# A change to a kernel

A Trainium2 kernel in raw Bass. Each change is traced through the code before it is run; then its result is given, and at the end why.

## The inputs

From the reference program:

~~~python
D_MODEL = 1024
BATCH = 1
SEQ = 1024
DEPTH = 1
D_MIX = D_MODEL
A_GROUPS = 8
A_GROUP_DIM = 64
A_WIDTH = A_GROUPS * A_GROUP_DIM
A_CONV = 3
DN_HEADS = 4
DN_HEAD_DIM = 128
DN_WIDTH = DN_HEADS * DN_HEAD_DIM
DN_CONV = 4
CHUNK = 64
D_FF = 2816
FF_CONV = 3
P_IN = 3 * A_WIDTH + 4 * DN_WIDTH + 2 * DN_HEADS
N_MOD = 6
EPS = 1e-6
kernel_name = "hybrid_shortconv_gdn_convffn_adaln"
_drawn_inputs = setup_inputs
def setup_inputs(seed: int = 0) -> dict:
    key = jax.random.key(seed)
    ks = jax.random.split(key, 20)
    f32 = jnp.float32
    def nrm(k, shape, s):
        return jax.random.normal(k, shape, f32) * s
    def gain(k, shape):
        return 1.0 + 0.02 * jax.random.normal(k, shape, f32)
    dt = jnp.exp(jax.random.uniform(ks[10], (DEPTH, DN_HEADS), f32, math.log(1e-3), math.log(1e-1)))
    return {
        'x': nrm(ks[0], (BATCH, SEQ, D_MODEL), 1.0),
        'c': nrm(ks[1], (BATCH, D_MODEL), 1.0),
        'ada_w': nrm(ks[2], (DEPTH, D_MODEL, N_MOD * D_MODEL), 0.5 * D_MODEL ** -0.5),
        'ada_b': nrm(ks[3], (DEPTH, N_MOD * D_MODEL), 0.02),
        'norm1_w': gain(ks[4], (DEPTH, D_MODEL)),
        'w_in': nrm(ks[5], (DEPTH, D_MODEL, P_IN), D_MODEL ** -0.5),
        'conv_a_w': nrm(ks[6], (DEPTH, A_CONV, A_WIDTH), A_CONV ** -0.5),
        'norm_a_w': gain(ks[7], (DEPTH, A_WIDTH)),
        'conv_qkv_w': nrm(ks[8], (DEPTH, DN_CONV, 3 * DN_WIDTH), DN_CONV ** -0.5),
        'a_log': jnp.log(jax.random.uniform(ks[9], (DEPTH, DN_HEADS), f32, 1.0, 16.0)),
        'dt_bias': dt + jnp.log(-jnp.expm1(-dt)),
        'norm_dn_w': gain(ks[11], (DEPTH, DN_HEAD_DIM)),
        'w_out': nrm(ks[12], (DEPTH, D_MIX, D_MODEL), D_MIX ** -0.5),
        'norm2_w': gain(ks[13], (DEPTH, D_MODEL)),
        'w_up': nrm(ks[14], (DEPTH, D_MODEL, 2 * D_FF), D_MODEL ** -0.5),
        'conv_ff_w': nrm(ks[15], (DEPTH, FF_CONV, 2 * D_FF), FF_CONV ** -0.5),
        'w_down': nrm(ks[16], (DEPTH, D_FF, D_MODEL), D_FF ** -0.5),
        'norm_f_w': gain(ks[17], (D_MODEL,)),
    }
def setup_inputs(seed=0):
    import zlib
    import numpy as np
    out = dict(_drawn_inputs(seed))
    spreads = {}
    factors = {'norm1_w': 6.676,
     'norm_a_w': 8.0,
     'a_log': 3.026,
     'norm_dn_w': 8.0,
     'norm2_w': 8.0,
     'norm_f_w': 2.887}
    for name, (base, spread) in spreads.items():
        noise = np.random.default_rng([zlib.crc32(name.encode()), seed]).standard_normal(out[name].shape)
        drawn = base * np.exp(spread * noise) if base else spread * noise
        out[name] = __import__('jax').numpy.asarray(drawn.astype(out[name].dtype))
    for name, factor in factors.items():
        out[name] = (out[name] * factor).astype(out[name].dtype)
    return out
~~~

## The kernel

This version passes the check below. Parts that the changes do not touch are left out, as marked.

~~~python
import math
from contextlib import ExitStack
import concourse.bass as bass
from concourse import mybir
F32 = mybir.dt.float32
F32R = mybir.dt.float32r
ALU = mybir.AluOpType
ACT = mybir.ActivationFunctionType
AX_X = mybir.AxisListType.X
P = 128
KIB = 1024
BANK = 512
def ds(start, n):
    return bass.ds(start, n)
def build_program(nc, x, c, ada_w, ada_b, norm1_w, w_in, conv_a_w, norm_a_w, conv_qkv_w, a_log,
                  dt_bias, norm_dn_w, w_out, norm2_w, w_up, conv_ff_w, w_down, norm_f_w, out):
    L, D = x.shape[1], x.shape[2]
# ... lines 18 to 20 left out
    NH = a_log.shape[1]
    KT = D // P
    TT = L // P
    AT = AW // P
    FT = DFF // P
    NMOD = ada_b.shape[1] // D
# ... lines 27 to 32 stand in the diff
        base = 16512 + 64
        def sb(name, offset, shape, dt=F32):
            return nc.alloc_sbuf_tensor_at(name, [P] + shape, dt, offset=offset)
# ... lines 36 to 38 left out
        o_w = base + 144 * KIB
# ... lines 40 to 42 left out
        k_t = sb("k_t", o_k, [NH, L])
# ... lines 44 to 46 left out
        cursor = [o_c]
# ... lines 48 to 53 left out
        ident = small("ident", [P])
        ones = small("ones", [P])
        causal = small("causal", [P])
# ... lines 57 to 63 stand in the diff
        col_a = small("col_a", [NA_ROWS])
# ... lines 65 to 81 left out
        beta = small("beta", [TT, NH])
# ... lines 83 to 88 stand in the diff
        rows_a = sb("rows_a", o_w + 24 * KIB, [P])
        rows_b = sb("rows_b", o_w + 24 * KIB + 512, [P])
# ... lines 91 to 114 left out
        pm_a = dn("pm_a", 3)
        pm_b = dn("pm_b", 4)
        lt = dn("lt", 5, 2)
        tm = dn("tm", 7, 2)
        um = dn("um", 9, 2)
# ... lines 120 to 124 left out
        rr = dn("rr", 20)
# ... lines 126 to 131 stand in the diff
                    sb("wo_split_6", o_w + 40 * KIB, [2, 2, D], F32R)]
        osq_room = sb("osq_room", o_w + 32 * KIB, [2, 2, BANK])
# ... lines 134 to 165 left out
        normf_row = sb("normf_row", base + 12 * KIB, [D])
        gate2_row = sb("gate2_row", base + 156 * KIB, [D])
# ... lines 168 to 173 stand in the diff
            return v if width is None else v.rearrange("p (q n) -> p q n", n=width)
        def sem(name):
            return ctx.enter_context(nc.semaphore(name))
        def sems(name, count):
            return [sem(f"{name}{n}") for n in range(count)]
        class s:
# ... lines 180 to 187 left out
            w_lo_done = sem("w_lo_done")
            ada_mm = sem("ada_mm")
# ... lines 190 to 193 left out
            ba_mm = sem("ba_mm")
            tile_mm = sem("tile_mm")
# ... lines 196 to 243 left out
            gates_ready = sem("gates_ready")
# ... lines 245 to 254 left out
            stat_ln = sem("stat_ln")
# ... lines 256 to 261 left out
            k_norm = sem("k_norm")
            conv_step = sem("conv_step")
# ... lines 264 to 267 left out
            dn_p_b = sem("dn_p_b")
# ... lines 269 to 271 left out
            dn_a = sem("dn_a")
# ... lines 273 to 277 left out
            dn_t1_copied = sem("dn_t1_copied")
# ... lines 279 to 285 stand in the diff
            ostat_ln = sem("ostat_ln")
# ... lines 287 to 295 left out
            rows_turned = sem("rows_turned")
# ... lines 297 to 312 stand in the diff
            dn_vn = sem("dn_vn")
# ... lines 314 to 319 left out
        def rows(ap):
# ... lines 321 to 335 left out
        UNITS = 2 * KT
        TH = TT // 2
# ... lines 338 to 342 left out
        def unit(store, part, u):
            half = u // KT
# ... lines 345 to 347 left out
        AX, AC, AB, K, Q, V, Z = range(7)
        NPOS = 7
        W_BASE = [2 * AW, AW, 0, 3 * AW + DNW, 3 * AW, 3 * AW + 2 * DNW, 3 * AW + 3 * DNW]
# ... lines 351 to 356 stand in the diff
        def use(pos, j):
            slot = W_SLOT[pos]
# ... lines 359 to 365 left out
        def slot_free(pos, j):
            before = [p for p in range(pos) if W_SLOT[p] == W_SLOT[pos]]
            if before:
# ... lines 369 to 381 stand in the diff
        def halves(ap, lev):
            b = 1 << lev
            return ap.rearrange("p h (a t n) -> p t (h a) n", t=2, n=b)
        def compact(ap, lev):
            return ap.rearrange("p (a n) -> p a n", n=1 << lev)
# ... lines 387 to 445 left out
        SUM_STEPS = 6
# ... lines 447 to 452 left out
        def _(sp):
# ... lines 454 to 480 left out
            def wait(sem, value):
                sp.wait_ge(sem, value)
                if not isinstance(value, int):
                    sp.sem_inc(s.sp_past_wait, 1)
# ... lines 485 to 511 left out
            sp.wait_ge(s.norm_lo_odd, UNITS // 2)
            sp.wait_ge(s.ba_mm, UNITS)
# ... lines 514 to 519 stand in the diff
                             allow_slow_non_contiguous=True).then_inc(s.rows_moved, 16)
            sp.wait_ge(s.tile_mm, NH * NPOS)
# ... lines 522 to 589 left out
        def _(pool):
            step = [0]
            def built(ins):
                step[0] += 1
                ins.then_inc(s.const_built, 1)
                pool.wait_ge(s.const_built, step[0])
# ... lines 596 to 646 left out
            def proj_round(j, last):
                for pos in range(1, NPOS):
                    proj_lo(pos, j)
                    for b in ADA_AFTER[pos - 1]:
                        ada_block(b, j)
                if not last:
                    proj_lo(AX, j + 1)
# ... lines 654 to 659 stand in the diff
# ... lines 660 to 673 left out
            def yb_lo(hd):
                pool.wait_ge(s.yb_hi, hd + 1)
                pool.tensor_tensor(h[:, :, 1, AT + hd, :], q_t[:, hd, :].rearrange("p (t n) -> p t n", n=P),
                                   h[:, :, 0, AT + hd, :].bitcast(F32), ALU.subtract).then_inc(s.yb_lo, 1)
# ... lines 678 to 694 stand in the diff
# ... lines 695 to 784 left out
        def _(act):
            def wait(sem, value):
                act.wait_ge(sem, value)
                if not isinstance(value, int):
                    act.sem_inc(s.act_past_wait, 1)
# ... lines 790 to 835 left out
            def proj_round(j, last):
                proj_hi(AC, j, j * NPOS)
                wait(s.tile_mm, j * NPOS + 1)
                act.activation(flat(a_t, j), bank(T_BANK[AX], 2), ACT.Copy).then_inc(s.ax_taken, 1)
                proj_hi(AB, j)
                wait(s.cx_ready, j + 1)
                tap(flat(a_t, j), cx[:, :], col_a, C_CA + 2 * AT + j, s.conv_tapped)
                proj_hi(K, j)
                wait(s.ya_raw, j + 1)
                wait(s.q_norm, j)
                squares_of(a_t, j, 0)
                proj_hi(Q, j, j * NPOS + 2)
                wait(s.tile_mm, j * NPOS + 4)
                tap(flat(k_t, j), bank(T_BANK[K], 2), col_b, C_QKV + 3 * 3 * NH + NH + j, s.conv_tapped)
                inverse_norm(3 * j, 1.0 / GROUP, None)
                proj_hi(V, j)
                wait(s.conv_step, 11 * j + 5)
                act.activation(flat(k_t, j), flat(k_t, j), ACT.Silu).then_inc(s.silu_done, 1)
                wait(s.silu_done, 3 * j + 1)
                wait(s.ya_norm, j + 1)
                squares_of(k_t, j, 1)
                wait(s.tile_mm, j * NPOS + 5)
                tap(flat(q_t, j), bank(T_BANK[Q], 2), col_b, C_QKV + 3 * 3 * NH + j, s.conv_tapped)
                proj_hi(Z, j)
                wait(s.conv_step, 11 * j + 8)
                act.activation(flat(q_t, j), flat(q_t, j), ACT.Silu).then_inc(s.silu_done, 1)
                wait(s.tile_mm, j * NPOS + 6)
                tap(flat(v_t, j), bank(T_BANK[V], 2), col_b, C_QKV + 3 * 3 * NH + 2 * NH + j, s.conv_tapped)
# ... lines 864 to 872 stand in the diff
                for half in range(2):
                    act.activation(flat(z_t, j)[:, half * BANK:(half + 1) * BANK], bank(T_BANK[Z] + half),
                                   ACT.Silu).then_inc(s.z_taken[half], 1)
                inverse_norm(3 * j + 2, 1.0, qscale_col)
# ... lines 877 to 882 left out
            def dn_step(n, slot, a, b, c):
# ... lines 884 to 938 left out
# ... lines 939 to 945 stand in the diff
            wait(s.dn_b, TT * B_STEPS)
# ... lines 947 to 1143 left out
        def _(dve):
# ... lines 1145 to 1166 left out
            for n in range(2, 4):
# ... lines 1168 to 1170 left out
                for k in range(1, KT):
# ... lines 1172 to 1178 stand in the diff
            dve.scalar_tensor_tensor(out=scale1[:, :], in0=mod[:, SC1:SC1 + KT], scalar=1.0,
# ... lines 1180 to 1182 left out
            for u in range(UNITS + 2):
# ... lines 1184 to 1194 left out
                if u >= 2 and u % 2:
                    v = u - 2
                    dve.wait_ge(s.norm_hi, v + 1)
                    dve.tensor_tensor(unit(h, 1, v), hf_unit(v), unit(h, 0, v).bitcast(F32),
                                      ALU.subtract).then_inc(s.norm_lo_odd, 1)
            for half in range(2):
# ... lines 1201 to 1207 stand in the diff
            dve.wait_ge(s.gate_rows_in, 32)
            dve.tensor_tensor(ba[:, :, NH:2 * NH], ba[:, :, NH:2 * NH],
                              gate_rows[:, 1:2, :].to_broadcast([P, TT, NH]), ALU.add).then_inc(s.gate_step, 1)
# ... lines 1211 to 1220 left out
            dve.scalar_tensor_tensor(out=g[:, :, :], in0=tmp_g[:, :, :], scalar=-1.0,
                                     in1=gate_rows[:, 0:1, :].to_broadcast([P, TT, NH]), op0=ALU.mult,
                                     op1=ALU.mult).then_inc(s.gate_step, 1)
# ... lines 1224 to 1230 stand in the diff
                dve.scalar_tensor_tensor(out=dst[:, lag:L], in0=src[:, 0:L - lag], scalar=weight,
                                         in1=dst[:, lag:L], op0=ALU.mult, op1=ALU.add).then_inc(done, 1)
            def conv4(j, dst, src, kind):
                col = C_QKV + kind * NH + j
                place = (1, 0, 2)[kind]
                steps = 11 * j + 2 + 3 * place
# ... lines 1237 to 1242 left out
            def squares_lo(store, j, n):
                dve.wait_ge(*((s.ya_raw, j + 1), (s.silu_done, 3 * j + 1), (s.silu_done, 3 * j + 2))[n])
                dve.wait_ge(*((s.q_norm, j), (s.ya_norm, j + 1), (s.k_norm, j + 1))[n])
                dve.tensor_tensor(sq[:, :], flat(store, j), flat(store, j), ALU.mult).then_inc(s.sq_raw, 1)
                dve.wait_ge(s.sq_raw, 3 * j + n + 1)
# ... lines 1248 to 1254 stand in the diff
                dve.wait_ge(s.conv_tapped, 4 * j + 1)
                conv_tap(flat(a_t, j), cx[:, :], col_a[:, ds(C_CA + AT + j, 1)], 1, s.conv_step)
                dve.wait_ge(s.conv_step, 11 * j + 1)
                conv_tap(flat(a_t, j), cx[:, :], col_a[:, ds(C_CA + j, 1)], 2, s.conv_step)
                dve.wait_ge(s.conv_step, 11 * j + 2)
                dve.wait_ge(s.tile_mm, j * NPOS + 3)
                dve.tensor_tensor(flat(a_t, j), bank(T_BANK[AB], 2), flat(a_t, j), ALU.mult).then_inc(s.ya_raw, 1)
                squares_lo(a_t, j, 0)
                conv4(j, flat(k_t, j), bank(T_BANK[K], 2), 1)
                dve.wait_ge(s.stat_rs, 3 * j + 1)
                dve.scalar_tensor_tensor(out=flat(a_t, j), in0=flat(a_t, j), scalar=col_a[:, ds(C_NA + j, 1)],
# ... lines 1266 to 1282 stand in the diff
                                     op1=ALU.mult).then_inc(s.mod_step, 1)
            def by_head(t):
                return t.unsqueeze(2).to_broadcast([P, NH, P])
            def chunk_cols(t, n):
# ... lines 1287 to 1319 stand in the diff
                    dve.wait_ge(s.dn_a, done + step)
                if b:
# ... lines 1322 to 1328 stand in the diff
                    after(A_SUM)
                    dve.tensor_tensor(dec[:, :, :], bank(0, 1, P), by_head(gc[:, :]), ALU.subtract).then_inc(s.dn_a, 1)
# ... lines 1331 to 1350 left out
                if a:
                    after(A_LT0)
                    dve.tensor_tensor(lt[:, slot, :, :], lt[:, slot, :, :], by_head(chunk_cols(beta, n)),
                                      ALU.mult).then_inc(s.dn_a, 1)
# ... lines 1355 to 1368 stand in the diff
                    dve.wait_ge(s.dn_kt, n + 1)
                    wait_reuse(dve, s.dn_o, n - 1)
                    dve.tensor_tensor(att[:, slot, :, :], bank(2, 1, P), dec[:, :, :], ALU.mult).then_inc(s.dn_a, 1)
# ... lines 1372 to 1379 left out
                if a:
                    dve.wait_ge(s.dn_kdec, n + 1)
                    wait_reuse(dve, s.dn_s, n - 1)
                    dve.tensor_tensor(kd[:, slot, :, :], bank(3, 1, P), by_head(kdec[:, :]),
# ... lines 1384 to 1399 stand in the diff
            dn_step(1, 1, True, True, False)
            with dve.Fori(0, TT // 2 - 1) as i:
# ... lines 1402 to 1581 left out
        def _(pe):
# ... lines 1583 to 1615 left out
            for blk in [4, 5, 6, 7, 0, 1, 2, 3, 8, 9, 10, 11, 12, 13, 14, 15]:
                n, cols = blk // 4, slice(blk % 4 * P, (blk % 4 + 1) * P)
# ... lines 1618 to 1623 left out
                for k in range(KT if n == 1 else 1):
# ... lines 1625 to 1631 stand in the diff
                    turn1(u + TURN_BANKS)
                beta_alpha(u)
            pe.wait_ge(s.ba_rows_ready, 2)
# ... lines 1635 to 1641 stand in the diff
# ... lines 1642 to 1645 left out
                for k in range(KT):
# ... lines 1647 to 1656 stand in the diff
                                      h_half(0, k, half), h_half(1, k, half)) for k in range(KT)])
                mm.then_inc(s.tile_mm, 1)
            def statistic(n, weights):
                pe.wait_ge(s.sq_ready, n + 1)
                pe.wait_ge(s.stat_ln, n)
                for half in range(2):
                    cols = slice(half * BANK, (half + 1) * BANK)
# ... lines 1664 to 1666 left out
            def ada_columns(j):
                pe.wait_ge(s.ada_summed, 8 * (j + 1))
                pe.wait_ge(s.mod_taken, j)
# ... lines 1670 to 1676 stand in the diff
                proj_tile(K, j, [(s.cx_ready, j + 1)] * 2)
                statistic(3 * j, group_ones_r)
# ... lines 1679 to 1691 stand in the diff
                if done is not None:
                    mm.then_inc(done, n)
            def level_p(lt_, tm_, p_bank, done):
                heads(bank(p_bank, 1, P), lt_, tm_, done)
            def level_t(lev, um_, pm, t_bank, done):
                first = lambda ap: ap.rearrange("p (a t n) -> p t a n", t=2, n=1 << lev)[:, 0, :, :]
                second = lambda ap: ap.rearrange("p (a t n) -> p t a n", t=2, n=1 << lev)[:, 1, :, :]
                half = P // 2
                dst = bank(t_bank)
                if lev < LEVELS - 1:
                    for hd in range(NH):
                        pe.matmul(dst[:, hd * half:(hd + 1) * half], um_[:, hd, :], first(pm[:, hd, :]),
                                  start=True, stop=True)
                for hd in range(NH):
                    mm = pe.matmul(dst[:, 2 * P + hd * half:2 * P + (hd + 1) * half], pm[:, hd, :],
                                   second(um_[:, hd, :]), start=True, stop=True)
                mm.then_inc(done, 1)
            def level_b(n, slot, index, part):
# ... lines 1710 to 1732 stand in the diff
                    wait_reuse(pe, s.dn_t1_copied, n)
# ... lines 1734 to 1747 left out
                if b:
# ... lines 1749 to 1755 stand in the diff
# ... lines 1756 to 1781 left out
                if c and not (isinstance(n, int) and n == TT + 1):
                    heads(bank(6, 1, P), kd[:, slot, :, :], vn, s.dn_s)
# ... lines 1784 to 1807 stand in the diff
                dn_step(2 * i + 3, 1, True, True, True)
            dn_step(TT, 0, False, True, True)
            dn_step(TT + 1, 1, False, False, True)
            def out_tile(n):
                group, half = n // (2 * TT), n % 2
                tt = n // 2 if group == 0 else ROWS2[n // 2 - TT]
                if n >= 4:
# ... lines 1815 to 1821 stand in the diff
# ... lines 1822 to 1824 left out
                dst = bank(n % 4)
                cols = slice(half * BANK, (half + 1) * BANK)
# ... lines 1827 to 1956 left out
~~~

## The check

Each version is built for the chip and then run in the instruction-level simulator with its race detector on. The run must end, and the outputs must be finite and agree with the reference within bounds. A version can fail by a data race, a semaphore race, a deadlock, NaN or inf, wrong values, a read of memory that it has not written, or a refusal by the build. The simulator fills memory that was never written with NaN and refuses most reads of bytes that still belong to an earlier tile.

## Change 1, to the kernel above

~~~diff
--- before.py
+++ after.py
@@ -27,6 +27,8 @@
     EPS = 1e-6
     GROUP = 64
     LEVELS = 7
+    SUB = 16
+    NB = P // SUB
     assert (L, D, AT, NH, DNW) == (1024, 1024, 4, 4, NH * P) and FT % 2 == 0
     ctx = ExitStack()
     with ctx:
@@ -57,7 +59,9 @@
         group_ones = small("group_ones", [P])
         ones_r = sb("ones_r", o_w + 52 * KIB, [P], F32R)
         group_ones_r = sb("group_ones_r", o_w + 52 * KIB + 4 * P, [P], F32R)
-        level_mask = sb("level_mask", o_w + 52 * KIB, [LEVELS, P])
+        B_LEVELS = list(range(int(math.log2(SUB)), LEVELS))
+        LB = len(B_LEVELS)
+        level_mask = sb("level_mask", o_w + 52 * KIB, [LB + 1, P])
         NA_ROWS = KT * 3 + NMOD * KT + AT + 1 + 3 * AT
         NB_ROWS = 4 * 3 * NH + 2 * FT
         NC_ROWS = 2 * 2 * FT
@@ -83,6 +87,10 @@
         neg_beta = small("neg_beta", [TT, NH])
         tmp_g = sb("tmp_g", o_w + 52 * KIB + 4 * LEVELS * P, [TT, NH])
         tmp_m = sb("tmp_m", o_w + 52 * KIB + 4 * LEVELS * P + 128, [TT, NH])
+        gate_by_head = sb("gate_by_head", cursor[0] - 4 * (TT * NH * 3 + 2 * NH + KT * 2 * NH + TT * 2 * NH),
+                       [2, NH * TT])
+        gate_lanes = sb("gate_lanes", cursor[0] - 4 * (TT * NH * 3 + 2 * NH + KT * 2 * NH), [2, 2, SUB])
+        gate_grid = sb("gate_grid", o_w + 54 * KIB, [2, P])
         gc = small("gc", [NH])
         kdec = small("kdec", [NH])
         cdec = small("cdec", [2, NH])
@@ -126,6 +134,13 @@
         vn = dn("vn", 21)
         st = dn("st", 22)
         vc = dn("vc", 23)
+        KK_ORDER = [0, 1, 3, 2]
+        kk_rows = [sb(f"kk_rows{hd}", o_w + o * KIB, [TT, P]) for hd, o in enumerate((16, 20, 32, 24))]
+        kk_lanes = sb("kk_lanes", o_w + 28 * KIB, [2, SUB, SUB])
+        lower_lanes = sb("lower_lanes", o_w + 30 * KIB, [2, SUB, SUB])
+        inv_lanes = sb("inv_lanes", o_w + 14 * KIB, [2, SUB, SUB])
+        sub_tmp = sb("sub_tmp", o_w + 12 * KIB, [2, SUB * SUB // 4])
+        inv_rows = sb("inv_rows", o_w + 54 * KIB, [NH, TT, SUB])
         h_room = sb("h_room", o_h, [TT, 2, 2, BANK])
         wo_split = [sb("wo_split_0", o_a, [2, 2, D], F32R), sb("wo_split_2", o_w, [2, 2, D], F32R),
                     sb("wo_split_4", o_w + 16 * KIB, [2, 2, D], F32R),
@@ -168,6 +183,9 @@
         junk = sb("junk", base + 124 * KIB, [D])
         act_dram = nc.dram_tensor("act_dram", [FT, P, L], F32).ap()
         gate_dram = nc.dram_tensor("gate_dram", [2, D], F32).ap()
+        grid_dram = nc.dram_tensor("grid_dram", [2, NH * TT, P], F32).ap()
+        kk_dram = nc.dram_tensor("kk_dram", [NH, TT, NB, SUB, SUB], F32).ap()
+        inv_dram = nc.dram_tensor("inv_dram", [NH, TT, NB, SUB, SUB], F32).ap()
         ps = ctx.enter_context(nc.psum_tensor("ps", [P, 8, BANK], F32))
         def bank(n, count=1, width=None):
             v = ps[:, n:n + count, :].rearrange("p b n -> p (b n)")
@@ -279,7 +297,11 @@
             dn_b = sem("dn_b")
             dn_v = sem("dn_v")
             dn_um_copied = sem("dn_um_copied")
-            dn_al = sem("dn_al")
+            dn_um = sem("dn_um")
+            kk_mm = sem("kk_mm")
+            kk_copied = sem("kk_copied")
+            diag_moved = sem("diag_moved")
+            lane_step = sem("lane_step")
             yb_rs_used = sem("yb_rs_used")
             osq_ready = sem("osq_ready")
             ostat_mm = sem("ostat_mm")
@@ -297,16 +319,12 @@
             norm_ms = sem("norm_ms")
             norm_xn = sem("norm_xn")
             ada_acc = sem("ada_acc")
-            ada_first_mm = sem("ada_first_mm")
             mod_step = sem("mod_step")
             ba_rows_ready = sem("ba_rows_ready")
-            ba_turned = sem("ba_turned")
             gate_step = sem("gate_step")
             sq_raw = sem("sq_raw")
             sq_ready = sem("sq_ready")
             mod_taken = sem("mod_taken")
-            dn_p_a = sem("dn_p_a")
-            dn_t_a = sem("dn_t_a")
             dn_t_b = sem("dn_t_b")
             dn_kk = sem("dn_kk")
             dn_s = sem("dn_s")
@@ -351,6 +369,7 @@
         W_SLOT = [0, 1, 2, 0, 1, 2, 1]
         USES = [W_SLOT.count(n) for n in range(WSLOTS)]
         T_BANK = [0, 2, 0, 2, 0, 2, 0]
+        KK_BANK = [4, 6, 4, 6]
         ADA_AFTER = {AX: [0], AC: [1], AB: [2], K: [3], Q: [4, 5], V: [6, 7]}
         def ada_columns_of(b):
             return ada_sum[:, b, :] if b < 6 else ada_raw[:, b % 2, 0, :]
@@ -369,13 +388,17 @@
                 return nth(before[-1], j)
             last = max(p for p in range(NPOS) if W_SLOT[p] == W_SLOT[pos])
             return nth(last, j) - NPOS if pos == AX else j * NPOS
-        A_LEVELS = [1]
-        B_LEVELS = list(range(2, LEVELS))
-        LA, LB = len(A_LEVELS), len(B_LEVELS)
-        (A_DIAG, A_SUM, A_DIFF, A_MIN, A_KDIFF, A_MASK, A_LT0, A_LT, A_M0, A_UM, A_ATT, A_KD,
-         A_CDEC) = range(1, 14)
+        (A_DIAG, A_SUM, A_DIFF, A_MIN, A_KDIFF, A_MASK, A_LT0, A_LT, A_ATT, A_KD, A_CDEC) = range(1, 12)
         A_STEPS = A_CDEC
         B_STEPS = 3 * LB - 1
+        (L_GRID, L_TAKEN, L_DIFF, L_MASKED, L_EXP, L_SCALED, L_CLEAR, L_IDENT, L_LOWER) = range(1, 10)
+        L_DONE = L_LOWER + 2 * (SUB - 1)
+        (M_GRID, M_GATES) = (16, 32)
+        M_KK_OUT = M_GATES + 16 * NH * NB
+        M_KK_IN = M_KK_OUT + 16
+        M_INV_OUT = M_KK_IN + 16
+        M_INV_FIRST = M_INV_OUT + 16
+        M_INV_REST = M_INV_FIRST + 16 * NH
         def wait_reuse(engine, sem, value):
             if not (isinstance(value, int) and value <= 0):
                 engine.wait_ge(sem, value)
@@ -514,6 +537,30 @@
             with sp.Fori(0, NH - 1) as j:
                 projection_loads(j, False)
             projection_loads(NH - 1, True)
+            sp.wait_ge(s.lane_step, L_TAKEN)
+            sp.dma_start(grid_dram.rearrange("a r n -> r a n"), gate_grid[0:NH * TT, :, :]).then_inc(s.diag_moved, 16)
+            sp.wait_ge(s.diag_moved, M_GRID)
+            sp.dma_start(gate_lanes[:, :, :, :], grid_dram.rearrange("a (m r) (b i) -> (r b) a m i", m=2, i=SUB)
+                         ).then_inc(s.diag_moved, 16)
+            for index, hd in enumerate(KK_ORDER):
+                sp.wait_ge(s.kk_copied, index + 1)
+                for b in range(NB):
+                    sp.dma_start(kk_dram[hd, :, b, :, :].rearrange("n r c -> r n c"),
+                                 kk_rows[hd][b * SUB:(b + 1) * SUB, :, b * SUB:(b + 1) * SUB]
+                                 ).then_inc(s.diag_moved, 16)
+            sp.wait_ge(s.diag_moved, M_KK_OUT)
+            sp.wait_ge(s.w_lo_done, NH * NPOS)
+            sp.dma_start(kk_lanes[:, :, :, :].rearrange("p m r c -> p m (r c)"),
+                         kk_dram.rearrange("(m h) n b r c -> (h n b) m (r c)", m=2)).then_inc(s.diag_moved, 16)
+            sp.wait_ge(s.lane_step, L_DONE)
+            sp.dma_start(inv_dram.rearrange("(m h) n b r c -> (h n b) m (r c)", m=2),
+                         inv_lanes[:, :, :, :].rearrange("p m r c -> p m (r c)")).then_inc(s.diag_moved, 16)
+            sp.wait_ge(s.diag_moved, M_INV_OUT)
+            inv_v = inv_dram.rearrange("h n b c i -> (b c) h n i")
+            sp.dma_start(inv_rows[:, :, 0, :], inv_v[:, :, 0, :]).then_inc(s.diag_moved, 16)
+            sp.wait_ge(s.diag_moved, M_INV_FIRST)
+            for hd in range(NH):
+                sp.dma_start(inv_rows[:, hd, 1:TT, :], inv_v[:, hd, 1:TT, :]).then_inc(s.diag_moved, 16)
             sp.wait_ge(s.mod_taken, NH)
             for n, column in enumerate((GT1, GT2)):
                 sp.dma_start(gate_dram[n].rearrange("(k p) -> p k", p=P), mod[:, column:column + KT],
@@ -654,6 +701,10 @@
             with pool.Fori(0, NH - 1) as j:
                 proj_round(j, False)
             proj_round(NH - 1, True)
+            pool.wait_ge(s.lane_step, L_DIFF)
+            pool.affine_select(out=lower_lanes[:, :, :, :], in_=lower_lanes[:, :, :, :], compare_op=ALU.is_ge,
+                               fill=-30000.0, base=-1, pattern=[[0, 2], [-1, SUB], [1, SUB]],
+                               channel_multiplier=0).then_inc(s.lane_step, 1)
             def dn_a(n, slot):
                 wait_reuse(pool, s.dn_r, n - 1)
                 pool.wait_ge(s.dn_egb, n + 1)
@@ -678,17 +729,24 @@
             pool.wait_ge(s.stat_mm, 3 * NH)
             pool.wait_ge(s.gates_ready, 1)
             built(pool.memset(level_mask[:, :, :], 0.0))
-            for lev in range(LEVELS):
+            for index, lev in enumerate(B_LEVELS):
                 b = 1 << lev
                 nb = P // (2 * b)
-                low = b if lev else 0
-                m = level_mask[:, lev, :].rearrange("p (a h n) -> p a h n", h=2, n=b)[:, :, 0 if lev else 1, :]
+                m = level_mask[:, index, :].rearrange("p (a h n) -> p a h n", h=2, n=b)[:, :, 0, :]
                 built(pool.memset(m, 1.0))
-                built(pool.affine_select(out=m, in_=m, compare_op=ALU.is_ge, fill=0.0, base=-low,
+                built(pool.affine_select(out=m, in_=m, compare_op=ALU.is_ge, fill=0.0, base=-b,
                                          pattern=[[-2 * b, nb], [0, b]], channel_multiplier=1))
-                built(pool.affine_select(out=m, in_=m, compare_op=ALU.is_ge, fill=0.0, base=low + b - 1,
+                built(pool.affine_select(out=m, in_=m, compare_op=ALU.is_ge, fill=0.0, base=2 * b - 1,
                                          pattern=[[2 * b, nb], [0, b]], channel_multiplier=-1))
+            m = level_mask[:, LB, :].rearrange("p (b n) -> p b n", n=SUB)
+            built(pool.memset(m, 1.0))
+            built(pool.affine_select(out=m, in_=m, compare_op=ALU.is_ge, fill=0.0, base=0,
+                                     pattern=[[-SUB, NB], [0, SUB]], channel_multiplier=1))
+            built(pool.affine_select(out=m, in_=m, compare_op=ALU.is_ge, fill=0.0, base=SUB - 1,
+                                     pattern=[[SUB, NB], [0, SUB]], channel_multiplier=-1))
             pool.sem_inc(s.masks_ready, 1)
+            pool.wait_ge(s.lane_step, L_DONE)
+            pool.wait_ge(s.diag_moved, M_KK_OUT)
             dn_a(0, 0)
             dn_a(1, 1)
             ya_lo(0)
@@ -864,9 +922,17 @@
                 inverse_norm(3 * j + 1, 1.0, None)
                 if not last:
                     proj_hi(AX, j + 1)
+                else:
+                    for index, hd in enumerate(KK_ORDER):
+                        act.wait_ge(s.kk_mm, index + 1)
+                        act.activation(kk_rows[hd][:, :, :].rearrange("p t n -> p (t n)"),
+                                       bank(KK_BANK[index], 2), ACT.Copy).then_inc(s.kk_copied, 1)
                 wait(s.silu_done, 3 * j + 2)
                 wait(s.k_norm, j + 1)
                 squares_of(q_t, j, 2)
+                if last:
+                    act.wait_ge(s.lane_step, L_MASKED)
+                    act.activation(lower_lanes[:, :, :, :], lower_lanes[:, :, :, :], ACT.Exp).then_inc(s.lane_step, 1)
                 wait(s.conv_step, 11 * j + 11)
                 act.activation(flat(v_t, j), flat(v_t, j), ACT.Silu).then_inc(s.silu_done, 1)
                 wait(s.tile_mm, j * NPOS + 7)
@@ -939,7 +1005,6 @@
             wo_hi(1)
             dn_step(TT, 0, False, True, True)
             wait(s.dn_a, TT * A_STEPS)
-            wait(s.dn_al, TT * 3 * LA)
             wait(s.dn_kg, TT)
             wait(s.dn_qd, TT)
             wo_hi(2)
@@ -1172,7 +1237,7 @@
                     dve.wait_ge(s.ada_acc, (n - 2) * KT + k)
                     dve.scalar_tensor_tensor(out=a[:, 0, :], in0=a[:, k, :], scalar=c_act[:, k:k + 1],
                                              in1=a[:, 0, :], op0=ALU.mult, op1=ALU.add).then_inc(s.ada_acc, 1)
-            dve.wait_ge(s.ada_first_mm, 1)
+            dve.wait_ge(s.rows_turned, 2)
             dve.tensor_tensor(mod[:, 0:2 * KT], bank(1)[:, 0:2 * KT],
                               col_a[:, C_ADAB:C_ADAB + 2 * KT], ALU.add).then_inc(s.mod_step, 1)
             dve.wait_ge(s.mod_step, 1)
@@ -1201,7 +1266,7 @@
                 dve.wait_ge(s.ba_mm, (half + 1) * KT)
                 dve.tensor_copy(ba_rows[0:2 * NH, half * BANK:(half + 1) * BANK],
                                 bank(BA_BANK[half])[0:2 * NH, :]).then_inc(s.ba_rows_ready, 1)
-            dve.wait_ge(s.ba_turned, 1)
+            dve.wait_ge(s.ba_mm, UNITS + 1)
             dve.tensor_copy(ba[:, :, :], bank(BA_BANK[0])[:, 0:TT * 2 * NH].rearrange("p (t n) -> p t n", n=2 * NH)
                             ).then_inc(s.gate_step, 1)
             dve.wait_ge(s.gate_step, 1)
@@ -1224,7 +1289,12 @@
             dve.wait_ge(s.gate_step, 6)
             dve.tensor_scalar(neg_dn_w[:, :], col_a[:, C_DN:C_DN + 1], -1.0, None, ALU.mult).then_inc(s.gate_step, 1)
             dve.wait_ge(s.gate_step, 7)
-            dve.tensor_scalar(neg_beta[:, :, :], beta[:, :, :], -1.0, None, ALU.mult).then_inc(s.gates_ready, 1)
+            dve.tensor_scalar(neg_beta[:, :, :], beta[:, :, :], -1.0, None, ALU.mult).then_inc(s.gate_step, 1)
+            for n, t in enumerate((g, beta)):
+                dve.tensor_copy(gate_by_head[:, n, :].rearrange("p (h t) -> p h t", t=TT),
+                                t[:, :, :].rearrange("p t h -> p h t")).then_inc(s.gate_step, 1)
+            dve.wait_ge(s.gate_step, 10)
+            dve.sem_inc(s.gates_ready, 1)
             def flat(store, j):
                 return store[:, ds(j, 1), :].rearrange("p a n -> p (a n)")
             def conv_tap(dst, src, weight, lag, done):
@@ -1248,7 +1318,45 @@
                 dve.wait_ge(s.sq_hi_done, 3 * j + n + 1)
                 dve.tensor_tensor(sq_lo[:, :], sq[:, :], sq_hi[:, :].bitcast(F32),
                                   ALU.subtract).then_inc(s.sq_ready, 1)
-            def proj_round(j):
+            def lane_gates():
+                dve.wait_ge(s.diag_moved, M_GATES)
+                dve.wait_ge(s.w_lo_done, NH * NPOS)
+                gates = gate_lanes[:, 0, :, :]
+                dve.tensor_tensor(lower_lanes[:, :, :, :], gates.unsqueeze(2).to_broadcast([P, 2, SUB, SUB]),
+                                  gates.unsqueeze(3).to_broadcast([P, 2, SUB, SUB]),
+                                  ALU.subtract).then_inc(s.lane_step, 1)
+            def lane_beta():
+                dve.wait_ge(s.lane_step, L_EXP)
+                dve.tensor_tensor(lower_lanes[:, :, :, :], lower_lanes[:, :, :, :],
+                                  gate_lanes[:, 1, :, :].unsqueeze(3).to_broadcast([P, 2, SUB, SUB]),
+                                  ALU.mult).then_inc(s.lane_step, 1)
+                dve.wait_ge(s.lane_step, L_SCALED)
+                dve.wait_ge(s.tile_mm, NH * NPOS)
+                dve.memset(inv_lanes[:, :, :, :], 0.0).then_inc(s.lane_step, 1)
+                dve.wait_ge(s.lane_step, L_CLEAR)
+                dve.memset(inv_lanes[:, :, :, :].rearrange("p m r c -> p m (r c)")[:, :, ::SUB + 1],
+                           1.0).then_inc(s.lane_step, 1)
+            def lane_inverse():
+                dve.wait_ge(s.diag_moved, M_KK_IN)
+                dve.wait_ge(s.lane_step, L_IDENT)
+                dve.tensor_tensor(lower_lanes[:, :, :, :], lower_lanes[:, :, :, :], kk_lanes[:, :, :, :],
+                                  ALU.mult).then_inc(s.lane_step, 1)
+                for j in range(SUB - 1):
+                    done = L_LOWER + 2 * j
+                    rows, cols = SUB - 1 - j, j + 1
+                    tmp = sub_tmp[:, :, 0:rows * cols].rearrange("p m (c i) -> p m c i", i=rows)
+                    below = inv_lanes[:, :, 0:cols, j + 1:SUB]
+                    dve.wait_ge(s.lane_step, done)
+                    dve.tensor_tensor(tmp, inv_lanes[:, :, 0:cols, j:j + 1].to_broadcast([P, 2, cols, rows]),
+                                      lower_lanes[:, :, j:j + 1, j + 1:SUB].to_broadcast([P, 2, cols, rows]),
+                                      ALU.mult).then_inc(s.lane_step, 1)
+                    dve.wait_ge(s.lane_step, done + 1)
+                    dve.tensor_tensor(below, below, tmp, ALU.subtract).then_inc(s.lane_step, 1)
+            def proj_round(j, last):
+                if last:
+                    dve.wait_ge(s.lane_step, L_GRID)
+                    dve.tensor_copy(gate_grid[0:NH * TT, :, :].rearrange("p a n -> p (a n)"),
+                                    bank(7)[0:NH * TT, 0:2 * P]).then_inc(s.lane_step, 1)
                 dve.wait_ge(s.ax_taken, j + 1)
                 dve.wait_ge(s.tile_mm, j * NPOS + 2)
                 dve.tensor_tensor(cx[:, :], bank(T_BANK[AC], 2), flat(a_t, j), ALU.mult).then_inc(s.cx_ready, 1)
@@ -1266,17 +1374,23 @@
                                          in1=sq[:, :], op0=ALU.mult, op1=ALU.mult).then_inc(s.ya_norm, 1)
                 squares_lo(k_t, j, 1)
                 conv4(j, flat(q_t, j), bank(T_BANK[Q], 2), 0)
+                if last:
+                    lane_gates()
                 conv4(j, flat(v_t, j), bank(T_BANK[V], 2), 2)
                 dve.wait_ge(s.stat_rs, 3 * j + 2)
                 dve.tensor_tensor(flat(k_t, j), flat(k_t, j), sq[:, :], ALU.mult).then_inc(s.k_norm, 1)
                 squares_lo(q_t, j, 2)
+                if last:
+                    lane_beta()
+                    lane_inverse()
                 dve.wait_ge(s.ada_mm, j + 1)
                 dve.tensor_tensor(mod[:, ds(GT1 + j * 8, 8)], bank(6)[:, 0:8],
                                   col_a[:, ds(C_ADAB + GT1 + j * 8, 8)], ALU.add).then_inc(s.mod_taken, 1)
                 dve.wait_ge(s.stat_rs, 3 * j + 3)
                 dve.tensor_tensor(flat(q_t, j), flat(q_t, j), sq[:, :], ALU.mult).then_inc(s.q_norm, 1)
-            with dve.Fori(0, NH) as j:
-                proj_round(j)
+            with dve.Fori(0, NH - 1) as j:
+                proj_round(j, False)
+            proj_round(NH - 1, True)
             dve.wait_ge(s.mod_taken, NH)
             dve.scalar_tensor_tensor(out=scale2[:, :], in0=mod[:, SC2:SC2 + KT], scalar=1.0,
                                      in1=col_a[:, C_N2:C_N2 + KT], op0=ALU.add,
@@ -1287,33 +1401,33 @@
                 return t[:, ds(n, 1), :].rearrange("p a h -> p (a h)")
             def all_heads(t):
                 return t[:, :].unsqueeze(1).to_broadcast([P, NH, P])
-            def level(lev, n, index, count, slot, pm, p_bank, t_bank, p_mm, t_mm, sem, steps, part):
-                mm_count = n * count + index + 1
-                done = n * steps + 3 * index
+            def level_b(n, slot, index, part):
+                lev, mm_count, done = B_LEVELS[index], n * LB + index + 1, n * B_STEPS + 3 * index
                 if part == "P":
-                    dve.wait_ge(p_mm, mm_count)
-                    if sem is s.dn_al and index == 0:
-                        dve.wait_ge(s.dn_a, n * A_STEPS + A_UM)
-                    dve.tensor_tensor(pm[:, :, :], bank(p_bank, 1, P),
-                                      level_mask[:, lev:lev + 1, :].to_broadcast([P, NH, P]),
-                                      ALU.mult).then_inc(sem, 1)
+                    dve.wait_ge(s.dn_p_b, mm_count)
+                    dve.tensor_tensor(pm_b[:, :, :], bank(4, 1, P),
+                                      level_mask[:, index:index + 1, :].to_broadcast([P, NH, P]),
+                                      ALU.mult).then_inc(s.dn_b, 1)
                     return
-                dve.wait_ge(t_mm, mm_count)
+                dve.wait_ge(s.dn_t_b, mm_count)
                 u = halves(um[:, slot, :, :], lev)[:, 1, :, :]
-                u_update = compact(bank(t_bank)[:, 2 * P:4 * P], lev)
+                u_update = compact(bank(5)[:, 2 * P:4 * P], lev)
                 if lev < LEVELS - 1:
                     tt = halves(tm[:, slot, :, :], lev)[:, 0, :, :]
-                    dve.tensor_tensor(tt, tt, compact(bank(t_bank)[:, 0:2 * P], lev),
-                                      ALU.subtract).then_inc(sem, 1)
-                    dve.tensor_tensor(u, u, u_update, ALU.subtract).then_inc(sem, 1)
+                    dve.tensor_tensor(tt, tt, compact(bank(5)[:, 0:2 * P], lev), ALU.subtract).then_inc(s.dn_b, 1)
+                    dve.tensor_tensor(u, u, u_update, ALU.subtract).then_inc(s.dn_b, 1)
                 else:
                     wait_reuse(dve, s.dn_v, n)
                     dve.tensor_tensor(halves(um_done[:, :, :], lev)[:, 1, :, :], u, u_update,
-                                      ALU.subtract).then_inc(sem, 1)
-            def level_a(n, slot, index, part):
-                level(A_LEVELS[index], n, index, LA, slot, pm_a, 1, 3, s.dn_p_a, s.dn_t_a, s.dn_al, 3 * LA, part)
-            def level_b(n, slot, index, part):
-                level(B_LEVELS[index], n, index, LB, slot, pm_b, 4, 5, s.dn_p_b, s.dn_t_b, s.dn_b, B_STEPS, part)
+                                      ALU.subtract).then_inc(s.dn_b, 1)
+            def spread(n, slot):
+                dve.wait_ge(s.diag_moved, M_INV_FIRST if isinstance(n, int) and n == 0 else M_INV_REST)
+                wait_reuse(dve, s.dn_t_b, LB * (n - 1))
+                wait_reuse(dve, s.dn_um_copied, n - 1)
+                dve.tensor_tensor(um[:, slot, :, :].rearrange("p h (b i) -> p h b i", i=SUB),
+                                  inv_rows[:, :, ds(n, 1), :].to_broadcast([P, NH, NB, SUB]),
+                                  level_mask[:, LB:LB + 1, :].rearrange("p a (b i) -> p a b i", i=SUB)
+                                  .to_broadcast([P, NH, NB, SUB]), ALU.mult).then_inc(s.dn_um, 1)
             def dn_step(n, slot, a, b, c):
                 done = n * A_STEPS
                 def after(step):
@@ -1322,7 +1436,6 @@
                     level_b(n - 1, 1 - slot, 0, "P")
                 if a:
                     dve.wait_ge(s.dn_egb, n + 1)
-                    wait_reuse(dve, s.dn_t_a, LA * n)
                     dve.tensor_tensor(pm_a[:, :, :], bank(0, 1, P), all_heads(ident), ALU.mult).then_inc(s.dn_a, 1)
                     after(A_DIAG)
                     dve.tensor_reduce(gc[:, :], pm_a[:, :, :], AX_X, ALU.add).then_inc(s.dn_a, 1)
@@ -1355,14 +1468,8 @@
                 if b:
                     level_b(n - 1, 1 - slot, 1, "T")
                 if a:
-                    after(A_LT)
-                    dve.tensor_tensor(pm_a[:, :, :], lt[:, slot, :, :],
-                                      level_mask[:, 0:1, :].to_broadcast([P, NH, P]), ALU.mult).then_inc(s.dn_a, 1)
-                    after(A_M0)
-                    wait_reuse(dve, s.dn_t_b, LB * (n - 1))
-                    wait_reuse(dve, s.dn_um_copied, n - 1)
-                    dve.tensor_tensor(um[:, slot, :, :], all_heads(ident), pm_a[:, :, :],
-                                      ALU.subtract).then_inc(s.dn_a, 1)
+                    if not (isinstance(n, int) and n == 0):
+                        spread(n, slot)
                 if b:
                     level_b(n - 1, 1 - slot, 2, "P")
                 if a:
@@ -1384,16 +1491,10 @@
                                       ALU.mult).then_inc(s.dn_a, 1)
                     wait_reuse(dve, s.dn_st, NH * n)
                     dve.tensor_copy(cdec[:, slot, :], egb[:, :, P - 1]).then_inc(s.dn_a, 1)
-                for index in range(3, max(LB, 3 + LA)):
-                    if b and index < LB:
-                        level_b(n - 1, 1 - slot, index, "P")
-                    if a and index - 3 < LA:
-                        level_a(n, slot, index - 3, "P")
-                    if b and index < LB:
-                        level_b(n - 1, 1 - slot, index, "T")
-                    if a and index - 3 < LA:
-                        level_a(n, slot, index - 3, "T")
+                if a and isinstance(n, int) and n == 0:
+                    spread(n, slot)
             dve.wait_ge(s.tile_mm, NH * NPOS)
+            dve.wait_ge(s.ada_mm, NH)
             dve.memset(st[:, :, :], 0.0).then_inc(s.dn_st, NH)
             dve.wait_ge(s.masks_ready, 1)
             dn_step(0, 0, True, False, False)
@@ -1625,7 +1726,7 @@
                     mm = pe.matmul(bank(1)[:, blk:blk + 1], ada_first[n][:, k, cols],
                                    c_act[:, k:k + 1] if n == 1 else ones[:, 0:1],
                                    start=(k == 0), stop=(n != 1 or k == KT - 1))
-            mm.then_inc(s.ada_first_mm, 1)
+            mm.then_inc(s.rows_turned, 1)
             pe.wait_ge(s.w_ba_in, 16)
             for u in range(UNITS):
                 if u + TURN_BANKS < UNITS:
@@ -1635,7 +1736,7 @@
             for tt in range(TT):
                 mm = pe.transpose(bank(BA_BANK[0])[:, tt * 2 * NH:(tt + 1) * 2 * NH],
                                   ba_rows[0:2 * NH, tt * P:(tt + 1) * P], ident[0:2 * NH, 0:2 * NH])
-            mm.then_inc(s.ba_turned, 1)
+            mm.then_inc(s.ba_mm, 1)
             def turn2(n):
                 pe.wait_ge(s.norm_xn, N2 + n + 1)
                 if n >= 2:
@@ -1647,10 +1748,30 @@
                     mm = pe.transpose(bank(turned_bank(n), 2, P)[:, k, :],
                                       xn2[:, n % 2, k * P:(k + 1) * P], ident[:, :])
                 mm.then_inc(s.norm_turned, 1)
-            def proj_tile(pos, j, free):
+            def kk_blocks(index):
+                hd = KK_ORDER[index]
+                pe.wait_ge(s.k_norm, hd + 1)
+                if index < 2:
+                    pe.wait_ge(s.stat_ln, 3 * NH - 1)
+                    pe.wait_ge(s.mod_taken, NH - 1)
+                    pe.wait_ge(s.lane_step, L_TAKEN)
+                else:
+                    pe.wait_ge(s.kk_copied, index - 1)
+                dst = bank(KK_BANK[index], 2, P)
+                for n in range(TT):
+                    keys = k_t[:, hd, n * P:(n + 1) * P]
+                    mm = pe.matmul(dst[:, n, :], keys, keys, start=True, stop=True)
+                mm.then_inc(s.kk_mm, 1)
+            def gate_rows_turned():
+                pe.wait_ge(s.gates_ready, 1)
+                pe.matmul(bank(7)[0:NH * TT, 0:P], gate_by_head[:, 0, :], causal[:, :], start=True, stop=True)
+                pe.transpose(bank(7)[0:NH * TT, P:2 * P], gate_by_head[:, 1, :], ident[:, :]).then_inc(s.lane_step, 1)
+            def proj_tile(pos, j, free, between=None):
                 slot = W_SLOT[pos]
                 pe.wait_ge(s.w_lo_done, nth(pos, j))
                 for half in range(2):
+                    if half and between is not None:
+                        between()
                     pe.wait_ge(*free[half])
                     mm = three_pass(bank(T_BANK[pos] + half),
                                     [(w_split[:, slot, 0, k, :], w_split[:, slot, 1, k, :],
@@ -1670,7 +1791,12 @@
                 for b in range(8):
                     mm = pe.matmul(bank(6)[:, b:b + 1], ada_columns_of(b), ones[:, 0:1], start=True, stop=True)
                 mm.then_inc(s.ada_mm, 1)
-            def proj_round(j):
+            def all_kk_blocks():
+                for index in range(NH):
+                    kk_blocks(index)
+            def proj_round(j, last):
+                if last:
+                    gate_rows_turned()
                 proj_tile(AX, j, [(s.z_taken[0], j), (s.z_taken[1], j)])
                 proj_tile(AC, j, [(s.conv_step, 11 * j)] * 2)
                 proj_tile(AB, j, [(s.ax_taken, j + 1)] * 2)
@@ -1679,13 +1805,16 @@
                 proj_tile(Q, j, [(s.ya_raw, j + 1)] * 2)
                 proj_tile(V, j, [(s.conv_step, 11 * j + 5)] * 2)
                 statistic(3 * j + 1, ones_r)
-                proj_tile(Z, j, [(s.conv_step, 11 * j + 8)] * 2)
+                proj_tile(Z, j, [(s.conv_step, 11 * j + 8)] * 2, all_kk_blocks if last else None)
+                if last:
+                    pe.wait_ge(s.kk_copied, NH)
                 statistic(3 * j + 2, ones_r)
                 ada_columns(j)
             pe.wait_ge(s.norm_lo, LO2)
             pe.wait_ge(s.norm_lo_odd, UNITS // 2)
-            with pe.Fori(0, NH) as j:
-                proj_round(j)
+            with pe.Fori(0, NH - 1) as j:
+                proj_round(j, False)
+            proj_round(NH - 1, True)
             def heads(dst, a, b, done=None, n=1):
                 for hd in range(NH):
                     mm = pe.matmul(dst[:, hd, :], a[:, hd, :], b[:, hd, :], start=True, stop=True)
@@ -1710,23 +1839,13 @@
                 done = n * B_STEPS + 3 * index
                 if part == "P":
                     if index == 0:
-                        pe.wait_ge(s.dn_al, (n + 1) * 3 * LA)
+                        pe.wait_ge(s.dn_t1_copied, n + 1)
+                        pe.wait_ge(s.dn_a, n * A_STEPS + A_LT)
                     wait_reuse(pe, s.dn_b, done)
                     level_p(lt[:, slot, :, :], tm[:, slot, :, :], 4, s.dn_p_b)
                 else:
                     pe.wait_ge(s.dn_b, done + 1)
                     level_t(B_LEVELS[index], um[:, slot, :, :], pm_b, 5, s.dn_t_b)
-            def level_a(n, slot, index, part):
-                done = n * 3 * LA + 3 * index
-                if part == "P":
-                    pe.wait_ge(s.dn_t1_copied, n + 1)
-                    pe.wait_ge(s.dn_a, n * A_STEPS + A_KD)
-                    if index:
-                        pe.wait_ge(s.dn_al, done)
-                    level_p(lt[:, slot, :, :], tm[:, slot, :, :], 1, s.dn_p_a)
-                else:
-                    pe.wait_ge(s.dn_al, done + 1)
-                    level_t(A_LEVELS[index], um[:, slot, :, :], pm_a, 3, s.dn_t_a)
             def dn_step(n, slot, a, b, c):
                 if a:
                     pe.wait_ge(s.dn_gb, n + 1)
@@ -1749,7 +1868,7 @@
                     level_b(n - 1, 1 - slot, 0, "T")
                 if a:
                     pe.wait_ge(s.dn_kc, n + 1)
-                    wait_reuse(pe, s.dn_al, n * 3 * LA)
+                    wait_reuse(pe, s.dn_a, (n - 1) * A_STEPS + A_LT0)
                     heads(bank(1, 1, P), kc, kc, s.dn_kk)
                 if b:
                     level_b(n - 1, 1 - slot, 1, "P")
@@ -1784,24 +1903,16 @@
                 if b:
                     level_b(n - 1, 1 - slot, 2, "T")
                 if a:
-                    pe.wait_ge(s.dn_a, n * A_STEPS + A_UM)
+                    pe.wait_ge(s.dn_um, n + 1)
+                    pe.wait_ge(s.dn_a, n * A_STEPS + A_KDIFF)
                     for hd in range(NH):
                         mm = pe.transpose(bank(0, 1, P)[:, hd, :], um[:, slot, hd, :], ident[:, :])
                     mm.then_inc(s.dn_t1, 1)
-                for index in range(3, max(LB, 3 + LA)):
-                    if b and index < LB:
-                        level_b(n - 1, 1 - slot, index, "P")
-                    if a and index - 3 < LA:
-                        level_a(n, slot, index - 3, "P")
-                    if b and index < LB:
-                        level_b(n - 1, 1 - slot, index, "T")
-                    if a and index - 3 < LA:
-                        level_a(n, slot, index - 3, "T")
             pe.wait_ge(s.z_taken[1], NH)
             pe.wait_ge(s.conv_step, 11 * NH)
+            dn_step(0, 0, True, False, False)
             pe.wait_ge(s.stat_ln, 3 * NH)
             pe.wait_ge(s.mod_taken, NH)
-            dn_step(0, 0, True, False, False)
             dn_step(1, 1, True, True, False)
             with pe.Fori(0, TT // 2 - 1) as i:
                 dn_step(2 * i + 2, 0, True, True, True)
@@ -1815,7 +1926,6 @@
                     pe.wait_ge(s.x2_out, n - 3)
                 if n == 0:
                     pe.wait_ge(s.dn_a, TT * A_STEPS)
-                    pe.wait_ge(s.dn_al, TT * 3 * LA)
                     pe.wait_ge(s.wo_lo, 4)
                     pe.wait_ge(s.ya_lo, AT)
                 if n == 2 * TT:
~~~

### Trace

1. The diff in order.
- Constants: SUB=16, NB=8. level_mask becomes [LB+1, P] with B_LEVELS=[4,5,6], LB=3.
- New small buffers: gate_by_head, gate_lanes, gate_grid.
- New areas in o_w: kk_rows at 16, 20, 32 and 24 KiB, kk_lanes at 28, lower_lanes at 30, inv_lanes at 14, sub_tmp at 12, inv_rows at 54.
- Three DRAM scratch tensors.
- Semaphores: dn_um, kk_mm, kk_copied, diag_moved and lane_step come in; dn_al, dn_p_a, dn_t_a, ada_first_mm and ba_turned go out. KK_BANK is [4,6,4,6].
- A_STEPS becomes 11, B_STEPS 8; L_ and M_ counts are added.
- SP: grid, lane, kk and inverse transfers.
- Pool: affine_select, new masks, two waits.
- ACT: kk copies and Exp in the last round; the dn_al wait goes.
- DVE: moved waits, gate copies, lane_gates, lane_beta, lane_inverse, a peeled last round, spread in place of level_a.
- PE: kk_blocks, gate_rows_turned, `between`, a peeled round, level_a removed, the stat_ln and mod_taken waits after dn_step(0).

2. Space. After neg_beta the offsets go back from the cursor, which itself stays: 4*(96+8+64+64)=928 bytes for gate_by_head (64 floats) and 672 bytes for gate_lanes (2*2*16=64 floats). These fit two 64-float buffers whose declarations are left out; by size they match ba and the beta/alpha weights. level_mask takes 4*512=2048 bytes, 52 to 54 KiB. gate_grid takes 54 to 55 KiB, and tmp_g starts at 55.5 KiB. inv_rows takes 512*4=2 KiB, 54 to 56 KiB, and is loaded long after the gates are finished. sub_tmp holds 2*64 floats; rows*cols peaks at 8*8=64. The sizes close.

3. Merged semaphores. PE adds the 17th ba_mm after the 16 unit increments, and DVE waits for UNITS+1=17. The earlier waits (half+1)*KT=8 and 16 are on the same counter and keep their meaning. rows_turned>=2 depends on how many increments precede it; those lines are left out.

4. Is the gate layout right? The matmul gives out[r,n]=sum_p g[p,r]*causal[p,n], with r=h*8+t. The lane DMA reads "(m r) (b i) -> (r b) a m i": r has stride 128, b stride 16, and 8*16=128, so they merge. kk_dram uses "(m h) n b r c -> (h n b) m (r c)". Both place (h%2, n, b) on a partition and h//2 in m. They agree.

5. Is the inverse right? lower_lanes[a,i]=G_i-G_a, kept where i-a-1>=0, then exp, then beta indexed by a. The old path takes bank(0)[p,n]-gc[p] and multiplies by beta per partition p, which is the same orientation. Column trips:
- j=0: rows 15, cols 1, X[0,1:16] -= X[0,0]*L[0,1:16].
- j=7: rows 8, cols 8.
- j=14: rows 1, cols 15.
Each trip waits on L_LOWER+2j and +1, and the last increment is 9+30=39=L_DONE. inv_rows puts (b c) on partitions and i on the free axis, and spread multiplies by the block mask. That is the transposed inverse, as um was. Operands have three free dims and are in SBUF. Values close.

6. Does the last round deadlock? PE writes bank 7 (lane_step 1), DVE copies it (2), and SP stores and reloads. DVE lane_gates sets 3, Pool sets 4 after its own last round, ACT Exp sets 5. DVE lane_beta then waits tile_mm=28, the Z tile, whose second half follows all_kk_blocks. kk index 2 is head 3 and needs k_norm=4, which DVE gives before lane_beta. ACT copies kk before its wait for Exp. Z does not need lane_beta. No cycle shows.

7. Banks 4 to 7 and the W slots. kk index 0 writes banks 4 and 5 after stat_ln=11. Index 1 writes 6 and 7 after mod_taken=3 and L_TAKEN. Indices 2 and 3 wait kk_copied 1 and 2. statistic(11) follows kk_copied=4. kk_rows at 16 and 20 KiB lie in W slot 2, last read by V's matmuls; the Trainium skill's TensorE page says matmuls complete in program order, so kk_mm covers them. inv_lanes and sub_tmp lie in slot 1 and wait for tile_mm=28.

8. The delta steps. Bank 1 is rewritten after (n-1)*11+7; at n=1 that is 7=A_LT0. The bank 0 transpose waits dn_um and A_KDIFF, with egb already awaited by DVE. um at 18 to 22 KiB overlaps kk_rows, but spread waits at least 592, past M_KK_OUT=544. tm slot 0 lies on inv_lanes and follows the um transpose, so after M_INV_OUT=576. Bank 3's reuse and ACT's first delta writes depend on left-out lines.

9. diag_moved by hand: M_GRID=16, M_GATES=32, M_KK_OUT=32+16*32=544, M_KK_IN=560, M_INV_OUT=576, M_INV_FIRST=592, M_INV_REST=656. SP waits 16 before issuing the lane DMA, 544 before the kk load, 576 before inv_rows, and 592 before the remaining four. After the kk load it waits L_DONE, which follows DVE's wait for 560. For 32 there is no SP wait: after the gate_lanes DMA comes `sp.wait_ge(s.kk_copied, index + 1)` and then eight kk_dram DMAs on the same semaphore.

10. Does kk_copied=1 imply that gate_lanes landed, or that DVE passed `dve.wait_ge(s.diag_moved, M_GATES)`? It comes from ACT after kk_mm=1. PE there waits k_norm=1, stat_ln=11, mod_taken=3 and L_TAKEN=2. ACT's own earlier waits reach conv_step 11j+8 and tile_mm j*7+6. In DVE's order conv_step 11j+8 is the end of q's conv, right before lane_gates. PE's Z half also waits only for 11j+8. Nothing follows lane_gates until head 3 needs k_norm=4. So the 16 DMAs of heads 0 and 1 may be in flight while DVE waits for 32. The Trainium skill's DMA page states that completion is not FIFO per issuing engine, and that two DMAs in flight on one semaphore can fill each other's count. Count 32 can be met by kk stores with part of gate_lanes missing. This stays open.

11. Weighing. The arithmetic, bank reuse and waits otherwise close on the printed lines. The wait on M_GATES can be met by increments of kk_dram stores, an ambiguity that SP's waits at M_GRID and M_INV_FIRST exclude elsewhere. In usual timing gate_lanes lands long before, so values would be right; only an ordering-based detector would report it. The forecast is a semaphore race, with a pass as the close alternative.

Verdict before the run: it fails with a semaphore race (chance of passing: 45 in 100).

### Result

The version failed with a semaphore race.

~~~text
SemaphoreRace: SP (I-422) increments semaphore 221:diag_moved from 32 to 48 and is not ordered after DVE (I-3946)'s wait for it >= 32, which can be met by SP (I-420) (incremented it to 32) and also by this update: on hardware the wait may pass after either.
~~~

## Trying a fix

Steps 9 and 10 found it: I-420 is the `gate_lanes` load reaching 32 (`M_GATES`), I-422 a `kk_dram` store reaching 48, I-3946 the wait in `lane_gates`. SP must wait for `M_GATES` before the first store; the other `diag_moved` counts are already separated.

~~~diff
--- before.py
+++ after.py
@@ -543,4 +543,5 @@
             sp.dma_start(gate_lanes[:, :, :, :], grid_dram.rearrange("a (m r) (b i) -> (r b) a m i", m=2, i=SUB)
                          ).then_inc(s.diag_moved, 16)
+            sp.wait_ge(s.diag_moved, M_GATES)
             for index, hd in enumerate(KK_ORDER):
                 sp.wait_ge(s.kk_copied, index + 1)
~~~

Every `kk_dram` store is now issued after both transfers counted in 32 have landed, so its increment is ordered after those that DVE's wait needs. No count or address changes, and the load needs nothing from a later SP instruction, so no cycle arises. The remaining risk is a second fault hidden behind the stop: a bank or `o_w` reuse in the delta steps, or a value error in the lane inverse. The traced arithmetic makes a pass more likely. Chance of passing: 74 in 100.

The patched version passed the check.

The run confirms that SP's own wait for `M_GATES` cures the race; the patched version was not run on a chip. It adds one wait, changes no data or address, and gives up only the overlap of the first `kk_dram` stores with the `gate_lanes` load. "SP must wait for `M_GATES`" is too strong: an SP wait for `lane_step` at `L_DIFF`, which DVE raises in `lane_gates` after its own wait, would also do. The printed lines show no other place to mend.

## Why change 1 failed

The deciding rule is one of ordering. For a wait for at least a count, a later increment is safe when it is ordered after the wait, or after the increments that the wait counted. The first store had neither order: `kk_copied`=1 needs nothing that DVE produces after `lane_gates`, and nothing made SP wait for the gate load.

Nothing protected these lines before the change, since `diag_moved` and its transfers came in with it.

The second half of the rule explains the later counts. SP waits for 544, 576 and 592 before it issues the next transfer, so those increments follow the ones that the waits of Pool and DVE counted, although SP does not wait there for either engine to have passed its wait. The passing run left these places as they were.

At 32 a chip could be harmed. The Trainium skill's DMA page says in-flight DMAs sharing a semaphore can fill each other's count, so `lane_gates` could read incomplete `gate_lanes`. Timing makes this improbable (not run).

The trace in hindsight. The forecast was right. Steps 9 and 10 decided it: no SP wait at 32, and no path from `lane_gates` back to `kk_copied`=1. The result settles that doubt.

Step 11's remark that SP's waits exclude the ambiguity elsewhere also holds. The patched version keeps DVE's wait for 592 and Pool's wait for 544 as they were and passes, because SP waited for each of those counts before it issued the next transfer.

Step 2's overlay on ba, step 3's rows_turned and step 8's buffer positions rested on left-out lines.

To carry over. When several DMAs share one counting semaphore, check for every intermediate value that an engine waits on that the next increment is ordered either after that wait or after the increments that it counted. The issuer's own wait for the value before its next DMA gives the second order, even when the other engine has not yet passed its wait.
